# A change to a kernel

A Trainium2 kernel in raw Bass. Each change is traced through the code before it is run; then its result is given, and at the end why.

## The inputs

From the reference program:

~~~python
D_MODEL = 1024
BATCH = 1
SEQ = 256
DEPTH = 2
DEC_BATCH = 8
DEC_SEQ = 1
PAST_LEN = 2048
PAGE_SIZE = 128
HD_A = 64
H_A = D_MODEL // HD_A
D_A = H_A * HD_A
W_LORA = 64
A_LORA = 64
G_LORA = 128
A_COLS = 3 * D_A + W_LORA + A_LORA + G_LORA
RWKV_GN_EPS = 6.4e-4
HD_B = 128
H_B = D_MODEL // HD_B
D_B = H_B * HD_B
CONV_W = 4
GDN_CHUNK = 64
B_COLS = 4 * D_B + 2 * H_B
IN_COLS = A_COLS + B_COLS + 2 * D_MODEL
D_FF = 2816
N_SUB = 3
FFN_RES = 0.5
RMS_EPS = 1e-6
kernel_name = 'hybrid_rwkv7_gdn_macaron_decoder_step'
_drawn_inputs = setup_inputs
def setup_inputs(seed: int = 0) -> dict:
    key = jax.random.key(seed)
    ks = jax.random.split(key, 40)
    f32 = jnp.float32
    def nrm(k, shape, s):
        return jax.random.normal(k, shape, f32) * s
    def uni(k, shape, lo, hi):
        return jax.random.uniform(k, shape, f32, minval=lo, maxval=hi)
    return {
        'x_prompt': nrm(ks[0], (BATCH, SEQ, D_MODEL), 1.0),
        'x_sample': nrm(ks[1], (DEC_BATCH, DEC_SEQ, D_MODEL), 1.0),
        'c_prompt': nrm(ks[2], (BATCH, D_MODEL), 1.0),
        'c_sample': nrm(ks[3], (DEC_BATCH, D_MODEL), 1.0),
        'state_rwkv_shift': nrm(ks[4], (DEPTH, DEC_BATCH, A_COLS), 1.0),
        'state_rwkv_wkv': nrm(ks[5], (DEPTH, DEC_BATCH, H_A, HD_A, HD_A), 0.1),
        'state_gdn_conv': nrm(ks[6], (DEPTH, DEC_BATCH, CONV_W - 1, 3 * D_B), 0.5),
        'state_gdn_ssm': nrm(ks[7], (DEPTH, DEC_BATCH, H_B, HD_B, HD_B), 0.05),
        'w_ada': nrm(ks[8], (DEPTH, D_MODEL, 3 * N_SUB * D_MODEL), 0.5 * D_MODEL ** -0.5),
        'b_ada': nrm(ks[9], (DEPTH, 3 * N_SUB * D_MODEL), 0.02),
        'norm_pre': 1.0 + nrm(ks[10], (DEPTH, N_SUB, D_MODEL), 0.1),
        'norm_post': 1.0 + nrm(ks[11], (DEPTH, N_SUB, D_MODEL), 0.1),
        'ffn_up': nrm(ks[12], (DEPTH, 2, D_MODEL, 2 * D_FF), D_MODEL ** -0.5),
        'ffn_down': nrm(ks[13], (DEPTH, 2, D_FF, D_MODEL), D_FF ** -0.5),
        'w_in': nrm(ks[14], (DEPTH, D_MODEL, IN_COLS), D_MODEL ** -0.5),
        'w_out': nrm(ks[15], (DEPTH, D_MODEL, D_MODEL), D_MODEL ** -0.5),
        'rwkv_mu': uni(ks[16], (DEPTH, A_COLS), 0.0, 1.0),
        'rwkv_w0': uni(ks[17], (DEPTH, D_A), -6.0, -1.0),
        'rwkv_w2': nrm(ks[18], (DEPTH, W_LORA, D_A), 0.5 * W_LORA ** -0.5),
        'rwkv_a0': nrm(ks[19], (DEPTH, D_A), 0.1),
        'rwkv_a2': nrm(ks[20], (DEPTH, A_LORA, D_A), A_LORA ** -0.5),
        'rwkv_g2': nrm(ks[21], (DEPTH, G_LORA, D_A), G_LORA ** -0.5),
        'rwkv_k_k': 0.85 + nrm(ks[22], (DEPTH, D_A), 0.05),
        'rwkv_k_a': 1.0 + nrm(ks[23], (DEPTH, D_A), 0.05),
        'rwkv_r_k': nrm(ks[24], (DEPTH, H_A, HD_A), 0.1),
        'rwkv_ln_w': 1.0 + nrm(ks[25], (DEPTH, D_A), 0.1),
        'rwkv_ln_b': nrm(ks[26], (DEPTH, D_A), 0.02),
        'gdn_conv': nrm(ks[27], (DEPTH, CONV_W, 3 * D_B), CONV_W ** -0.5),
        'gdn_a_log': jnp.log(uni(ks[28], (DEPTH, H_B), 1.0, 16.0)),
        'gdn_dt_bias': jnp.log(jnp.expm1(uni(ks[29], (DEPTH, H_B), 0.001, 0.1))),
        'gdn_norm_w': 1.0 + nrm(ks[30], (DEPTH, HD_B), 0.1),
    }
def setup_inputs(seed=0):
    import zlib
    import numpy as np
    out = dict(_drawn_inputs(seed))
    spreads = {}
    factors = {'rwkv_ln_b': 8.0}
    for name, (base, spread) in spreads.items():
        noise = np.random.default_rng([zlib.crc32(name.encode()), seed]).standard_normal(out[name].shape)
        drawn = base * np.exp(spread * noise) if base else spread * noise
        out[name] = __import__('jax').numpy.asarray(drawn.astype(out[name].dtype))
    for name, factor in factors.items():
        out[name] = (out[name] * factor).astype(out[name].dtype)
    return out
~~~

## The kernel

This version passes the check below. Parts that the changes do not touch are left out, as marked.

~~~python
import itertools
from contextlib import ExitStack
import concourse.bass as bass
from concourse import mybir
F32, F32R = mybir.dt.float32, mybir.dt.float32r
ALU = mybir.AluOpType
ACT = mybir.ActivationFunctionType
AX_X = mybir.AxisListType.X
P = 128
DEPTH, D = 2, 1024
NT = D // P
NPR, NS = 256, 8
T = NPR + NS
C = 64
NC = NPR // C
NROW = NS + 1
H_A, HD_A = 16, 64
H_B, HD_B = 8, 128
# ... lines 19 to 21 left out
Q_TILES = Q_COLS // P
# ... lines 23 to 41 left out
UNITS = 16
HALVES = (slice(0, 64), slice(64, 128))
LN_EXP, SILU_TANH, SIGMOID = "natural_log_exp_and_others", "silu_and_others", "sigmoid_and_others"
TURNS = 76
PREP0, CONV0, SEQ0, MOUT, LAST_AT = 5, 28, 42, 54, 55
# ... lines 47 to 50 left out
class Signal:
    def __init__(self, sem, step=1):
        self.sem, self.step = sem, step
# ... lines 54 to 58 left out
    def one(self):
        self.posted += 1
        return self.step
    def all(self):
        return self.nth(self.posted)
    def next(self, eng, n=1):
        self.taken[id(eng)] = self.taken.get(id(eng), 0) + n
        return self.at(self.taken[id(eng)])
    def at(self, n):
        return self.nth(self.base + n)
    def nth(self, n):
        assert n > 0
        return self.step * n
def ffn_pieces(l, i_ffn, turn):
    if l or turn >= (FT + 6, ADA_LATE * (ADA_UNITS + 1))[i_ffn]:
        return 0
    return 2 if i_ffn == 0 and turn in (1, 3) else 1
def ffn_units(l, i_ffn, turn):
    first = sum(ffn_pieces(l, i_ffn, t) for t in range(turn))
    return sum(n % (ADA_UNITS + 1) < ADA_UNITS for n in range(first, first + ffn_pieces(l, i_ffn, turn)))
# ... lines 79 to 81 left out
TILES = [("in", 24), ("in", 25)]
TILES += [("in", b + j) for j in range(NT) for b in (NT, 0, 2 * NT)]
TILES += [("in", A_TILES + b + n) for n in range(H_B) for b in (0, NT, 2 * NT)]
# ... lines 85 to 92 stand in the diff
    for l in range(DEPTH):
        units = ada_units(0, ADA_FIRST, ADA_FFN) if l == 0 else []
        for t in range(FT):
# ... lines 96 to 104 left out
        if l + 1 < DEPTH:
            units += ada_units(l + 1, 0, ADA_FFN)
        first, piece = len(plan), 0
        for t in range(TURNS):
            plan += [(l, *k) for k in TILES[t:t + 1] if t > 1] or [(l, *k) for k in TILES[0:2] if t == 0]
# ... lines 110 to 123 left out
def ring_slots(plan, in_mixing):
    ended, count = [-1] * RING, [0] * RING
    slot, before, nth_load = [], [], []
# ... lines 127 to 139 left out
def build(nc, I, O):
    ctx = ExitStack()
    with ctx:
# ... lines 143 to 150 left out
        def signal(name, step=1):
            s = Signal(ctx.enter_context(nc.semaphore(name)), step)
            signals.append(s)
            return s
# ... lines 155 to 159 left out
        masks = sb("masks", 2, 64)
        level = sb("level", 2, 32)
# ... lines 162 to 166 left out
        xT = sb("xT", NT, T)
# ... lines 168 to 174 left out
        QK, HI_AT, ZG, WORK = A_TILES * T, A_TILES * T + Q_TILES * (T + 3), 15384, 21720
# ... lines 176 to 190 left out
        qk = part(big, QK, Q_TILES, T + 3)
# ... lines 192 to 213 left out
        last = part(big, ZG + 4160, 6, P)
        unit_rs_t = part(big, ZG + 5696, 2, T)
        g_lt = part(big, WORK, UNITS, C)
        g_at = part(big, WORK + 1024, UNITS, C)
        g_kbe = part(big, WORK + 2048, 2, H_B, HD_B)
# ... lines 219 to 243 left out
        g_states = (part(big, 20 * T, H_B, HD_B), part(big, 12 * T, H_B, HD_B))
# ... lines 245 to 257 left out
        rs = sb("rs", T)
        pcol = sb("pcol", 3 * P)
        ncol = sb("ncol", NT + A_TILES)
        modv = sb("modv", ADA_TILES, NROW)
        mod_a = sb("mod_a", 3 * NT, NROW)
# ... lines 263 to 272 left out
        ends = svx[:, 0:498]
# ... lines 274 to 293 left out
        banks = [ctx.enter_context(nc.psum_tensor(f"bank{n}", [P, 512], F32)) for n in range(8)]
# ... lines 295 to 301 left out
        lin_done = signal("lin_done")
        hi_ready = signal("hi_ready")
# ... lines 304 to 310 stand in the diff
        edge_tr = signal("edge_tr")
        c_ready = signal("c_ready")
# ... lines 313 to 315 left out
        pool_done = signal("pool_done")
        ada_evicted = signal("ada_evicted")
        ada_sum = signal("ada_sum")
        ada_taken = signal("ada_taken")
        sq_ready = signal("sq_ready")
        ss_done = signal("ss_done")
        rs_ready = signal("rs_ready")
        scaled = signal("scaled")
# ... lines 324 to 332 left out
        st_out = signal("st_out", 16)
# ... lines 334 to 361 left out
        gw_pe = signal("gw_pe")
# ... lines 363 to 397 left out
        lora_in, g2_in = signal("lora_in", 16), signal("g2_in", 16)
# ... lines 399 to 409 left out
        ends_taken = signal("ends_taken")
# ... lines 411 to 436 left out
        act_chain = signal("act_chain")
        dve_chain = signal("dve_chain")
# ... lines 439 to 441 left out
        def bm(ap, n):
            return ap.unsqueeze(1).to_broadcast([ap.shape[0], n, ap.shape[1]])
# ... lines 444 to 462 left out
        def gather(act, run):
# ... lines 464 to 470 left out
            for rows, cols, part_of in blocks():
                act.dma_start(lt_blocks[part_of, :, :].rearrange("u s t -> s u t"), lt[rows, :, cols]).then_inc(block_in.sem, block_in.one())
# ... lines 473 to 551 left out
        def invert_dve(dve, run, s):
# ... lines 553 to 555 left out
            if s % 2 == 0:
                by = level[:, n - 4, :].rearrange("p (a t) -> p a t", t=1 << n).unsqueeze(1).to_broadcast([P, UNITS, 32 >> n, 1 << n])
                dve.tensor_tensor(level_cols(x_b, n, 0), level_bank(2, n), by, ALU.mult).then_inc(inv_x.sem, inv_x.one())
# ... lines 559 to 566 left out
            dve.scalar_tensor_tensor(into, level_bank(3, 4), upper[:, n - 4:n - 3], tt_1, ALU.mult, ALU.add).then_inc(inv_t.sem, inv_t.one())
# ... lines 568 to 574 left out
        slot, before, nth_load = ring_slots(plan, in_mixing)
        where = {key: n for n, key in enumerate(plan)}
# ... lines 577 to 584 left out
        def loaded(eng, n):
            eng.wait_ge(w_in_slot[slot[n]].sem, w_in_slot[slot[n]].nth(nth_load[n]))
# ... lines 587 to 593 left out
        def low(dve, m):
            n, (kt, cols) = where[splits[m]], tile_size(*splits[m][1:])
            size = kt * cols
            dve.wait_ge(hi_ready.sem, hi_ready.nth(m + 1))
# ... lines 598 to 603 left out
        with nc.Block() as block:
            @block.sync
            def _(sp):
                sp.dma_start(c_rows[0:8, :], I["c_prompt"].rearrange("b (j f) -> (b j) f", f=P)).then_inc(c_in.sem, c_in.one())
                sp.dma_start(c_rows[8:72, :], I["c_sample"].rearrange("b (j f) -> (b j) f", f=P)).then_inc(c_in.sem, c_in.one())
                sp.dma_start(x_rows[:, :, :], I["x_prompt"][0].rearrange("(a p) f -> p a f", p=P)).then_inc(x_in.sem, x_in.one())
                sp.dma_start(xs_rows[0:64, :], I["x_sample"].rearrange("b a (j f) -> (b a j) f", f=P)).then_inc(x_in.sem, x_in.one())
            @block.gpsimd
            def _(pool):
# ... lines 613 to 618 left out
                pool.affine_select(out=ident[:, :], in_=ident[:, :], pattern=[[-1, P]], base=0, channel_multiplier=1,
                                   compare_op=ALU.not_equal, fill=1.0).then_inc(pool_done.sem, pool_done.one())
# ... lines 621 to 625 left out
                pool.memset(mean_all[:, :], 1.0 / D).then_inc(pool_done.sem, pool_done.one())
# ... lines 627 to 649 left out
                pool.memset(level[64:128, 0, 0:1], -1.0).then_inc(pool_done.sem, pool_done.one())
            @block.tensor
            def _(pe):
                pe.wait_ge(pool_done.sem, pool_done.nth(1))
# ... lines 654 to 664 left out
            def _(dve):
                dve.wait_ge(pool_done.sem, pool_done.nth(1))
                dve.tensor_tensor(ident64[:, :], ident[:, 0:64], ident[:, 64:128], ALU.add)
                dve.memset(q_decay[:, :], 0.0)
                dve.memset(ysel[:, :], 0.0).then_inc(dve_chain.sem, dve_chain.one())
                dve.wait_ge(dve_chain.sem, dve_chain.all())
                for g in range(4):
# ... lines 672 to 675 left out
                    dve.tensor_copy(ysel[q, NS * g:NS * g + NS], ident[q, 32 * g:32 * g + NS]).then_inc(dve_chain.sem, dve_chain.one())
                    dve.wait_ge(dve_chain.sem, dve_chain.all())
# ... lines 678 to 681 left out
            def _(sp):
                def k_tiles(w, m, c0, n):
                    return w[m, :, c0:c0 + n].rearrange("(k p) n -> p k n", p=P)
                def load(n):
# ... lines 686 to 688 left out
                    if before[n] >= 0:
                        sp.wait_ge(lin_done.sem, lin_done.nth(before[n] + 1))
# ... lines 691 to 695 left out
                    elif kind in ("up0", "up1"):
                        src = k_tiles(I["ffn_up"][:, int(kind[2])], m, (t % 2) * D_FF + t // 2 * P, P)
                    elif kind in ("down0", "down1"):
                        k0, o = DOWN[t % 3][0], t // 3
                        src = I["ffn_down"][m, int(kind[4])][k0 * P:(k0 + kt) * P, o * P:(o + 1) * P].rearrange(
                            "(k p) n -> p k n", p=P)
                    elif kind == "out":
                        src = k_tiles(I["w_out"], m, P * t, P)
# ... lines 704 to 709 stand in the diff
                        sp.wait_ge(lin_done.sem, done((lora_layer, "down0", 3 * NT - 1)))
# ... lines 711 to 716 stand in the diff
                def _(pe):
                    def mm(out, lhsT, rhs, start=True, stop=True):
                        return pe.matmul(out, lhsT, rhs, start=start, stop=stop)
                    def weights(key):
                        m, n = split_no[key], where[key]
                        kt, cols = tile_size(*key[1:])
                        pe.wait_ge(lo_ready.sem, lo_ready.nth(m + 1))
# ... lines 724 to 743 left out
                    def ada_piece():
                        b, u = divmod(next(pe_piece), ADA_UNITS + 1)
                        if u == ADA_UNITS:
                            pe.wait_ge(ada_evicted.sem, ada_evicted.nth(b + 1))
# ... lines 748 to 752 left out
                        if u == 0 and b:
                            pe.wait_ge(ada_taken.sem, ada_taken.nth(b))
# ... lines 755 to 778 left out
                    def ffn(i_ffn):
                        for t in range(FT):
# ... lines 781 to 788 left out
                            if i_ffn == 1 and t % 2 and t // 2 < H_B:
                                n = t // 2
                                rows, e = slice(32 * (n % 4), 32 * (n % 4) + NS), n // 4
# ... lines 792 to 811 left out
                        if l == 0:
                            pe.wait_ge(ada_taken.sem, ada_taken.nth((ADA_FFN, ADA_MIX + ADA_FFN)[i_ffn]))
                        mean_square()
                    out_base = (0, NT + PROJ + NT)
                    if l == 0:
                        pe.wait_ge(sel_ready.sem, sel_ready.next(pe))
                        pe.wait_ge(pool_done.sem, pool_done.nth(2))
# ... lines 819 to 840 left out
                    def loras(s):
                        if s == 0:
                            pe.wait_ge(lora_x.sem, lora_x.next(pe))
                            pe.wait_ge(lora_in.sem, lora_in.nth(2 * (l + 1)))
# ... lines 845 to 940 left out
                    def samples(s):
# ... lines 942 to 966 left out
                        if s == 10:
                            pe.wait_ge(ys_ready.sem, ys_ready.next(pe))
                            if l == 0:
                                pe.wait_ge(ada_taken.sem, ada_taken.nth(ADA_MIX + ADA_FFN - ADA_LATE))
                            else:
                                pe.wait_ge(ada_taken.sem, ada_taken.nth(len(ada)))
# ... lines 973 to 978 left out
                        if s == 12:
                            pe.wait_ge(s_act.sem, s_act.at(3))
                            mm(banks[7][:, 64:128], ones_half[:, :], rs[:, 0:64]).then_inc(s_pe.sem, s_pe.one())
# ... lines 982 to 987 left out
                    def row_scalars():
                        pe.wait_ge(rows_ready.sem, rows_ready.next(pe))
                        pe.wait_ge(ends_taken.sem, ends_taken.at(1))
# ... lines 991 to 1000 left out
                    def group_norm(j, s):
# ... lines 1002 to 1008 left out
                            mm(out[:, 0:NPR], centre[:, :], pa[:, j, 0:NPR]).then_inc(gn_mean.sem, gn_mean.one())
                        if s == 1:
# ... lines 1011 to 1017 stand in the diff
                            mm(banks[4][:, NPR:2 * NPR], lora_g2[j], pa[:, 25, 0:NPR]).then_inc(gn_gate.sem, gn_gate.one())
                    def head(n, s):
# ... lines 1020 to 1027 left out
                        if s == 1:
# ... lines 1029 to 1033 left out
                            for c in range(NC):
                                hf, cp = HALVES[c % 2], c // 2
# ... lines 1036 to 1040 left out
                            else:
                                pe.wait_ge(ends_taken.sem, ends_taken.at(1))
# ... lines 1043 to 1047 left out
                    for t in range(TURNS):
# ... lines 1049 to 1060 left out
                        if t == LAST_AT:
# ... lines 1062 to 1072 left out
                        if t - SAMP0 < 7:
                            samples(t - SAMP0)
                        ada_pieces(mix_pieces(l, t))
# ... lines 1076 to 1086 stand in the diff
                                pe.wait_ge(sg_taken.sem, sg_taken.at(1))
                            if 2 * cp + g == 2:
                                pe.wait_ge(qk_taken.sem, qk_taken.at(1))
                            for n in range(4 * g, 4 * g + 4):
                                for hf in HALVES:
                                    i = mm(banks[(4, 5, 6, 0)[2 * cp + g]][hf, (n % 4) * P:(n % 4 + 1) * P],
                                           g_lt[hf, 2 * n + cp, :], g_bv(hf, cp, n))
                            i.then_inc(gw_pe.sem, gw_pe.one())
                    def attend(c):
                        hf, cp = HALVES[c % 2], c // 2
                        for n in range(H_B):
                            vn = g_vn[hf, n, :] if c else g_bv(hf, 0, n)
                            i = mm(banks[5 + n // 4][:, (n % 4) * P:(n % 4 + 1) * P], g_kd(hf, cp, n), vn)
# ... lines 1100 to 1111 stand in the diff
                        for n in range(H_B):
                            g, e = n % 4, n // 4
                            rows = slice(32 * g, 32 * g + NS)
                            mm(banks[3][rows, e * P:(e + 1) * P], qk[:, 16 + n, 259:267], ident[:, :])
                            i = mm(banks[3][rows, 256 + e * P:256 + (e + 1) * P], qk[:, 8 + n, 259:267], ident[:, :])
# ... lines 1117 to 1124 left out
                    def post_sum(c):
# ... lines 1126 to 1128 left out
                        elif c < NC:
# ... lines 1130 to 1136 left out
                    for c in range(1, NC):
# ... lines 1138 to 1142 left out
                        hf, cp = HALVES[c % 2], c // 2
# ... lines 1144 to 1169 left out
                def _(act):
                    def row_load(dst, src):
                        act.dma_start(dst, src).then_inc(rows_in.sem, rows_in.one())
                    def tiles(ap):
                        return ap.rearrange("(j f) -> j f", f=P)
                    def load_parameters(m):
# ... lines 1176 to 1192 left out
                        act.dma_start(O["sample_gdn_conv"][m, :, 0:2, :], I["state_gdn_conv"][m, :, 1:3, :]).then_inc(st_out.sem, st_out.one())
                    def ada_piece():
# ... lines 1195 to 1199 left out
                        elif u == ADA_UNITS:
                            act.wait_ge(ada_sum.sem, ada_sum.nth(b + 1))
                            act.copy(modv[:, 4 * ada[b][1]:4 * ada[b][1] + 4, :],
                                     banks[7][:, 256:256 + 4 * NROW].rearrange("p (m r) -> p m r", m=4)).then_inc(ada_taken.sem, ada_taken.one())
# ... lines 1204 to 1211 left out
                    def square_input(start=False):
                        for j in range(NT):
                            if j == 0 or not start:
                                act.wait_ge(x_ready.sem, x_ready.next(act))
                            act.activation(h[:, j, :], xT[:, j, :], ACT.Square).then_inc(sq_ready.sem, sq_ready.one())
                    def enter(sub, hi):
                        for j in range(NT + 1):
                            if j < NT:
                                act.wait_ge(scaled.sem, scaled.next(act))
                                act.activation(h[:, j, 0:NPR], h[:, j, 0:NPR], ACT.Identity, bias=modv[:, 3 * NT * sub + j, 0:1],
                                               scale=mod_a[:, NT * sub + j, 0:1]).then_inc(act_chain.sem, act_chain.one())
                                affine = act_chain.all()
                            if j:
                                act.wait_ge(act_chain.sem, before_it)
                                act.copy(hi[:, j - 1, :], h[:, j - 1, :]).then_inc(cut_ready.sem, cut_ready.one())
                            before_it = affine
                    def normalise(bank=7):
                        act.wait_ge(ss_done.sem, ss_done.next(act))
                        rsqrt(rs[:, :], banks[bank][:, 0:T], 1.0, 0).then_inc(rs_ready.sem, rs_ready.one())
                        act.wait_ge(rs_ready.sem, rs_ready.all())
                    def leave(o, bank, key, sub, square, scale=1.0):
                        act.wait_ge(lin_done.sem, done((l, *key)))
                        act.activation(square, bank[:, 0:T], ACT.Square, scale=scale).then_inc(sq_ready.sem, sq_ready.one())
                        act.activation(y[:, o, 0:NPR], bank[:, 0:NPR], ACT.Copy, scale=mod_g[:, NT * sub + o, 0:1])
                        act.copy(y[:, o, NPR:T], bank[:, NPR:T]).then_inc(out_taken.sem, out_taken.one())
                    def ffn(i_ffn):
                        enter(2 * i_ffn, hi_ffn)
                        act.preload_act_table_set(SILU_TANH)
                        for t in range(FT):
# ... lines 1241 to 1251 left out
                            if i_ffn == 1 and l + 1 < DEPTH and t == 2:
# ... lines 1253 to 1265 left out
                    if l == 0:
                        act.preload_act_table_set(SILU_TANH)
                        load_parameters(0)
                        act.wait_ge(pool_done.sem, pool_done.nth(2))
# ... lines 1270 to 1275 stand in the diff
                            act.copy(xT[:, j:j + 4, a * P:(a + 1) * P], banks[n][:, :].rearrange("p (j t) -> p j t", j=4))
                        act.copy(xT[:, :, NPR:T], banks[5][:, 0:64].rearrange("p (b j) -> p j b", j=NT)).then_inc(x_ready.sem, x_ready.one())
                        square_input(True)
# ... lines 1279 to 1287 stand in the diff
                    for m in range(0 if l else 2):
                        high(act, m)
# ... lines 1290 to 1294 left out
                    def dense(t):
                        k, (kind, i) = t, TILES[t]
# ... lines 1297 to 1303 left out
                        elif k < A_TILES + Q_TILES:
                            if k == A_TILES:
                                act.wait_ge(pads.sem, pads.next(act))
                            act.copy(qk[:, i - A_TILES, 3:T + 3], src)
                            o = act.copy(ends_q[:, :, i - A_TILES], bank[:, NPR - 3:T])
                        elif kind == "ab":
                            o = act.copy(abr[0:8, i, :], bank[0:8, 0:T])
                        elif i < NT:
                            o = act.copy(zs[:, i, :], src)
                        else:
                            if i == NT:
# ... lines 1315 to 1320 stand in the diff
                        for j in (2 * s, 2 * s + 1):
                            for g, bias in enumerate((w0, a0)):
                                act.wait_ge(lora_done.sem, lora_done.at(2 * j + g + 1))
                                act.activation(qk[:, NT * g + j, 3:T + 3], banks[2 + 2 * (j % 2) + g][:, 0:T], ACT.Sigmoid,
# ... lines 1325 to 1350 left out
                    def conv_tap(m):
# ... lines 1352 to 1357 left out
                        act.activation(conv_acc[m], qk[:, i, 0:NPR], ACT.Copy, scale=convw[:, 0, i:i + 1]).then_inc(conv_tapped.sem, conv_tapped.one())
                    def conv_silu(m):
                        i = NT * (m % 3) + m // 3
                        act.wait_ge(conv_ready.sem, conv_ready.at(m + 1))
                        act.activation(qk[:, i, 3:NPR + 3], conv_acc[m], ACT.Silu).then_inc(conv_done.sem, conv_done.one())
# ... lines 1363 to 1372 left out
                    def last_state():
# ... lines 1374 to 1376 left out
                        for g in range(2):
                            act.dma_start(O["prompt_rwkv_wkv"][l, 0].rearrange("(j g) v k -> g v j k", g=2)[g],
                                          ws_a[64 * g:64 * g + 64, :, :]).then_inc(st_out.sem, st_out.one())
                        act.dma_start(pa[:, 2 * NT:3 * NT, 0:P], I["rwkv_g2"][l].rearrange("p (j f) -> p j f", f=P)).then_inc(g2_in.sem, g2_in.one())
                    def ends_out():
                        act.wait_ge(ends_tr.sem, ends_tr.next(act))
                        act.wait_ge(mo_taken.sem, mo_taken.at(1))
# ... lines 1384 to 1401 stand in the diff
                            act.wait_ge(samp_silu.sem, samp_silu.next(act))
                        else:
                            act.wait_ge(unit_ss.sem, unit_ss.at(n))
                        act.activation(unit_t, qk[:, n:n + NT + 1:NT, 3:T + 3], ACT.Square).then_inc(unit_sq.sem, unit_sq.one())
# ... lines 1406 to 1414 left out
                    def rows(s):
# ... lines 1416 to 1463 left out
                    def samples(s):
# ... lines 1465 to 1478 left out
                        if s == 11:
                            act.wait_ge(s_pe.sem, s_pe.at(4))
                            act.activation(rs[:, 0:64], banks[7][:, 0:64], ACT.Square).then_inc(s_act.sem, s_act.one())
                        if s == 12:
                            act.wait_ge(s_pe.sem, s_pe.at(5))
                            rsqrt(rs[:, 64:128], banks[7][:, 64:128], 1.0 / HD_A, 2).then_inc(s_act.sem, s_act.one())
# ... lines 1485 to 1493 left out
                    for t in range(TURNS):
# ... lines 1495 to 1530 left out
                        if t == CONV0 + Q_TILES:
                            act.wait_ge(samp_conv.sem, samp_conv.next(act))
                            act.activation(qk[:, :, NPR + 3:T + 3], convs, ACT.Silu).then_inc(samp_silu.sem, samp_silu.one())
# ... lines 1534 to 1558 left out
                    act.wait_ge(lin_done.sem, done((l, *TILES[PROJ - 1])))
# ... lines 1560 to 1566 left out
                    act.wait_ge(inv_t.sem, inv_t.at(6))
                    see_state(0)
                    see_state(1)
# ... lines 1570 to 1576 stand in the diff
                        if c and c < NC:
                            act.wait_ge(post_ss.sem, post_ss.at(c))
                        act.activation(post_t[c][1], src, ACT.Square).then_inc(post_sq.sem, post_sq.one())
                        return act.copy(y[:, :, post_cols[c]], src)
                    def post_scale(c):
                        act.wait_ge(post_ss.sem, post_ss.at(c + 1))
                        if c and c < NC:
                            act.wait_ge(scaled.sem, scaled.at(2 * NT + c))
                        bank = banks[3 if c < NC else 1][:, 0:512 if c < NC else 64]
                        rsqrt(post_t[c][0], bank.rearrange("p (n t) -> p n t", n=H_B), 1.0 / HD_B, 0).then_inc(post_rs.sem, post_rs.one())
                    def post_cut(c):
                        act.wait_ge(scaled.sem, scaled.next(act))
# ... lines 1589 to 1610 left out
                    act.dma_start(O["prompt_gdn_ssm"][l, 0].rearrange("h k v -> k h v"), g_states[(NC - 1) % 2][:, :, :]).then_inc(st_out.sem, st_out.one())
                    act.wait_ge(merged.sem, merged.at(NC + 1))
                    load_samples(samp_both, sa_in)
                    def state_piece(t):
                        n, even = t // 2 - 1, t % 2 == 0
                        if t and even and n < H_B:
                            act.wait_ge(s2_done.sem, s2_done.at(n + 1))
                            act.dma_start(sample_state(O["sample_gdn_ssm"][l], n), gs_kept[n % 3]).then_inc(gk_out[n % 3].sem, gk_out[n % 3].one())
# ... lines 1619 to 1637 left out
                    act.wait_ge(st_out.sem, st_out.all())
                @block.vector
                def _(dve):
                    def tt(out, a, b, op=ALU.mult):
                        return dve.tensor_tensor(out, a, b, op)
                    def stt(out, a, s, b, op0, op1):
                        return dve.scalar_tensor_tensor(out, a, s, b, op0, op1)
                    def take_parameters():
# ... lines 1646 to 1653 left out
                        dve.tensor_scalar(ncol[:, 0:NT], k_a, -1.0, 1.0, ALU.mult, ALU.add)
                        dve.tensor_scalar(ncol[:, NT:NT + A_TILES], mu, -1.0, 1.0, ALU.mult, ALU.add)
                        tt(shp[:, :, :], shp[:, :, :], bc(mu, NS)).then_inc(dve_chain.sem, dve_chain.one())
                        dve.wait_ge(dve_chain.sem, dve_chain.all())
                    def conditioning(first, last):
                        dve.wait_ge(ada_taken.sem, ada_taken.nth(ada.index((l, last - 1)) + 1))
                        m = slice(4 * first, 4 * last)
                        tt(modv[:, m, :], modv[:, m, :], bc(bada[:, m], NROW), ALU.add).then_inc(dve_chain.sem, dve_chain.one())
                        dve.wait_ge(dve_chain.sem, dve_chain.all())
                    def scales(s):
                        sub, m = slice(NT * s, NT * (s + 1)), 3 * NT * s
                        stt(mod_a[:, sub, :], modv[:, m + NT:m + 2 * NT, :], 1.0, bc(npre[:, sub], NROW), ALU.add, ALU.mult).then_inc(dve_chain.sem, dve_chain.one())
                        dve.wait_ge(dve_chain.sem, dve_chain.all())
                    def gate_of(s):
                        sub, m = slice(NT * s, NT * (s + 1)), 3 * NT * s
# ... lines 1669 to 1684 stand in the diff
                                tt(h_lo[:, n, :], h[:, n, :], hi[:, n, :].bitcast(F32), ALU.subtract).then_inc(h_ready.sem, h_ready.one())
                    def sub_out(s):
                        dve.wait_ge(out_taken.sem, out_taken.at((NT, NT + PROJ + NT, NT + PROJ + 2 * NT)[s]))
                        ys = y[:, :, NPR:T]
                        tt(ys, ys, mod_g[:, NT * s:NT * (s + 1), 1:NROW]).then_inc(dve_chain.sem, dve_chain.one())
                        dve.wait_ge(dve_chain.sem, dve_chain.all())
                        dve.wait_ge(rs_ready.sem, rs_ready.next(dve))
                        for j in range(NT + 1):
                            if j < NT:
                                tt(y[:, j, :], y[:, j, :], rs[:, :]).then_inc(dve_chain.sem, dve_chain.one())
                                normed = dve_chain.all()
                            if j:
                                dve.wait_ge(dve_chain.sem, before_it)
                                tt(xT[:, j - 1, :], xT[:, j - 1, :], y[:, j - 1, :], ALU.add).then_inc(x_ready.sem, x_ready.one())
                            before_it = normed
                    def next_layer():
                        dve.wait_ge(ada_taken.sem, ada_taken.nth(ada.index((l + 1, ADA_FFN - 1)) + 1))
                        m = slice(0, 4 * ADA_FFN)
                        tt(modv[:, m, :], modv[:, m, :], bc(bada[:, m], NROW), ALU.add).then_inc(dve_chain.sem, dve_chain.one())
                        dve.wait_ge(dve_chain.sem, dve_chain.all())
# ... lines 1705 to 1707 left out
                    def ffn(i_ffn):
                        sub_in(2 * i_ffn, hi_ffn)
                        for t in range(FT):
# ... lines 1711 to 1718 left out
                            tt(hid, hid, banks[2 + t % 2][:, 0:T]).then_inc(dve_chain.sem, dve_chain.one())
                            dve.wait_ge(dve_chain.sem, dve_chain.all())
                            dve.tensor_copy(hid_hi[:, t, :], hid).then_inc(dve_chain.sem, dve_chain.one())
                            dve.wait_ge(dve_chain.sem, dve_chain.all())
# ... lines 1723 to 1731 left out
                        if i_ffn == 1 and l + 1 < DEPTH:
                            take_parameters()
# ... lines 1734 to 1739 stand in the diff
                    for m in range(0 if l else 2):
                        low(dve, m)
                    ffn(0)
# ... lines 1743 to 1749 stand in the diff
                        for n in range(2):
                            i = dve.tensor_scalar(upper[:, n:n + 1], upper[:, n:n + 1], 0.5 ** (4 + n), 1.0, ALU.mult, ALU.add)
                        i.then_inc(dve_chain.sem, dve_chain.one())
                        dve.wait_ge(dve_chain.sem, dve_chain.all())
                    def settle(i):
                        i.then_inc(dve_chain.sem, dve_chain.one())
                        dve.wait_ge(dve_chain.sem, dve_chain.all())
                    def dense(t):
                        k, (kind, i) = t, TILES[t]
                        ahead(dve, low, (l, kind, i))
                        if k < A_TILES:
                            dve.wait_ge(out_taken.sem, out_taken.at(NT + k + 1))
                            stt(pa[:, i, 1:NPR], banks[k % 2][:, 0:NPR - 1], mu[:, i:i + 1], pa[:, i, 1:NPR], ALU.mult,
# ... lines 1763 to 1767 left out
                    def prep(j, s):
                        r, k, v = (pa[:, NT * n + j, 0:NPR] for n in range(3))
                        if s == 0:
# ... lines 1771 to 1774 left out
                            dve.tensor_tensor_scan(gc_i, carry[:, 0:NPR], sw[j], 0.0, ALU.mult, ALU.add).then_inc(scanned.sem, scanned.one())
# ... lines 1776 to 1839 left out
                    def rows(s):
# ... lines 1841 to 1852 left out
                        if s == 1:
                            dve.wait_ge(gdn_rows_a.sem, gdn_rows_a.next(dve))
                            dve.wait_ge(ends_taken.sem, ends_taken.at(1))
                            dve.memset(banks[5][:, 64:72], 0.0)
                            dve.tensor_copy(q_decay[0:8, NS:2 * NS], row[6][:, NPR:T])
                            stt(row[7], row[6], -1.0, row[1], ALU.mult, ALU.mult).then_inc(rows_ready.sem, rows_ready.one())
# ... lines 1859 to 1870 left out
                    def head(n, s):
                        if s == 0:
# ... lines 1873 to 1877 left out
                            for c in range(NC):
                                hf, cp = HALVES[c % 2], c // 2
# ... lines 1880 to 2034 left out
                    for c in range(NC):
                        hf, cp = HALVES[c % 2], c // 2
# ... lines 2037 to 2166 left out
~~~

## The check

Each version is built for the chip and then run in the instruction-level simulator with its race detector on. The run must end, and the outputs must be finite and agree with the reference within bounds. A version can fail by a data race, a semaphore race, a deadlock, NaN or inf, wrong values, a read of memory that it has not written, or a refusal by the build. The simulator fills memory that was never written with NaN and refuses most reads of bytes that still belong to an earlier tile.

## Change 1, to the kernel above

~~~diff
--- before.py
+++ after.py
@@ -85,8 +85,8 @@
 TILES += [("ab", 0), ("ab", 1)] + [("zg", n) for n in range(3 * NT)]
 def mix_pieces(l, turn):
     if l == 0:
-        return 1 if turn < 75 else 0
-    return 1 if turn % 2 == 0 or turn in (1, 3) else 0
+        return 1 if turn != 1 else 0
+    return 1 if turn % 2 == 0 or turn in (3, 5) else 0
 def weight_plan():
     plan = ada_units(0, 0, ADA_FIRST)
     in_mixing = set()
@@ -304,7 +304,7 @@
         lo_ready = signal("lo_ready")
         lora_done = signal("lora_done")
         rows_in = signal("rows_in", 16)
-        masks_in = signal("masks_in", 16)
+        side_out = signal("side_out", 16)
         tr_done = signal("tr_done")
         cols_ready = signal("cols_ready")
         x_ready = signal("x_ready")
@@ -704,6 +704,18 @@
                     else:
                         src = k_tiles(I["w_in"], m, {"in": 0, "ab": AB_COL, "zg": Z_COL}[kind] + cols * t, cols)
                     sp.dma_start(ring[:, slot[n], 0:kt * cols].rearrange("p (k n) -> p k n", k=kt), src).then_inc(into.sem, into.one())
+                def ends(m):
+                    sp.wait_ge(ends_taken.sem, ends_taken.nth(m + 1))
+                    for dst, rows, n in ((O["prompt_rwkv_shift"][m].rearrange("b (j f) -> (b j) f", f=P), 26, 0),
+                                         (O["sample_rwkv_shift"][m, 0:4].rearrange("b (j f) -> (b j) f", f=P), 104, 1),
+                                         (O["sample_rwkv_shift"][m, 4:8].rearrange("b (j f) -> (b j) f", f=P), 104, 2),
+                                         (O["prompt_gdn_conv"][m, 0].rearrange("i (j f) -> (i j) f", f=P), 72, 3)):
+                        sp.dma_start(dst, last[0:rows, n, :]).then_inc(side_out.sem, side_out.one())
+                    for n in range(2):
+                        for b in range(4):
+                            sp.dma_start(O["sample_gdn_conv"][m, 4 * n + b, 2].rearrange("(j f) -> j f", f=P),
+                                         last[24 * b:24 * b + 24, 4 + n, :]).then_inc(side_out.sem, side_out.one())
+                ends_layer = 0
                 lora_layer = 0
                 for n in sorted(range(len(plan)), key=lambda n: before[n]):
                     if lora_layer < DEPTH and before[n] >= where[(lora_layer, "down0", 3 * NT - 1)]:
@@ -711,6 +723,9 @@
                         for name, rows in (("w2", HALVES[0]), ("a2", HALVES[1])):
                             sp.dma_start(lora_w2a2[rows, :], I["rwkv_" + name][lora_layer]).then_inc(lora_in.sem, lora_in.one())
                         lora_layer += 1
+                    if ends_layer < DEPTH and before[n] >= where[(ends_layer, *TILES[LAST_AT + 2])]:
+                        ends(ends_layer)
+                        ends_layer += 1
                     load(n)
             for l in range(DEPTH):
                 @block.tensor
@@ -1011,7 +1026,7 @@
                             pe.wait_ge(gn_sq.sem, gn_sq.at(j + 1))
                             mm(out[:, NPR:2 * NPR], ones_half[:, :], gn_square).then_inc(gn_sum.sem, gn_sum.one())
                             if j == 0:
-                                pe.wait_ge(g2_in.sem, g2_in.next(pe))
+                                pe.wait_ge(g2_in.sem, g2_in.nth(3 + l))
                             else:
                                 pe.wait_ge(gn_out.sem, gn_out.at(j))
                             pe.wait_ge(gdn_dve.sem, gdn_dve.at(min(H_B, GN0 + j - HEAD0)))
@@ -1076,11 +1091,13 @@
                     pe.wait_ge(inv_t.sem, inv_t.at(6))
                     pe.wait_ge(inv_c.sem, inv_c.at(3))
                     pe.wait_ge(out_taken.sem, out_taken.at(NT + PROJ))
-                    for c in range(1, NC):
-                        hf, cp = HALVES[c % 2], c // 2
+                    for chunks in ((1, 2), (3,)):
                         for n in range(H_B):
-                            i = mm(banks[c][:, n * C:(n + 1) * C], g_kbe[hf, cp, n, :], g_lt[hf, 2 * n + cp, :])
-                        i.then_inc(gw_pe.sem, gw_pe.one())
+                            for c in chunks:
+                                hf, cp = HALVES[c % 2], c // 2
+                                i = mm(banks[c][:, n * C:(n + 1) * C], g_kbe[hf, cp, n, :], g_lt[hf, 2 * n + cp, :])
+                                if n == H_B - 1:
+                                    i.then_inc(gw_pe.sem, gw_pe.one())
                     for cp in range(2):
                         for g in range(2):
                             if 2 * cp + g == 1:
@@ -1100,12 +1117,12 @@
                         i.then_inc(gc_sp.sem, gc_sp.one())
                         if c:
                             pe.wait_ge(gc_yc.sem, gc_yc.at(c))
+                        y_c = [banks[4][:, n * C:(n + 1) * C] for n in range(H_B)]
+                        for n in range(H_B if c else 0):
+                            mm(y_c[n], g_states[(c - 1) % 2][:, n, :], qk[:, n, 3 + c * C:3 + (c + 1) * C], True, False)
                         for n in range(H_B):
                             vn = g_vn[hf, n, :] if c else g_bv(hf, 0, n)
-                            out = banks[4][:, n * C:(n + 1) * C]
-                            if c:
-                                mm(out, g_states[(c - 1) % 2][:, n, :], qk[:, n, 3 + c * C:3 + (c + 1) * C], True, False)
-                            i = mm(out, vn, g_at[hf, 2 * n + cp, :], c == 0, True)
+                            i = mm(y_c[n], vn, g_at[hf, 2 * n + cp, :], c == 0, True)
                         i.then_inc(gc_y.sem, gc_y.one())
                     def sample_rows():
                         pe.wait_ge(zeroed.sem, zeroed.next(pe))
@@ -1270,6 +1287,9 @@
                         act.wait_ge(edge_tr.sem, edge_tr.nth(1))
                         act.activation(c32[:, :, 0:NROW], banks[6][:, 0:72].rearrange("p (r j) -> p j r", j=NT), ACT.Silu).then_inc(c_ready.sem, c_ready.one())
                         act.preload_act_table_set(LN_EXP)
+                        act.wait_ge(pool_done.sem, pool_done.nth(3))
+                        act.dma_start(masks[64:128, :, :], masks[0:64, :, :]).then_inc(g2_in.sem, g2_in.one())
+                        act.dma_start(level[64:128, :, :], level[0:64, :, :]).then_inc(g2_in.sem, g2_in.one())
                         act.wait_ge(edge_tr.sem, edge_tr.nth(2))
                         for n in range(4):
                             a, j = n // 2, 4 * (n % 2)
@@ -1279,9 +1299,6 @@
                         ada_pieces(ADA_UNITS)
                         normalise(0)
                         ada_pieces(ADA_FIRST * (ADA_UNITS + 1) - ADA_UNITS)
-                        act.wait_ge(pool_done.sem, pool_done.nth(3))
-                        act.dma_start(masks[64:128, :, :], masks[0:64, :, :]).then_inc(masks_in.sem, masks_in.one())
-                        act.dma_start(level[64:128, :, :], level[0:64, :, :]).then_inc(masks_in.sem, masks_in.one())
                     else:
                         square_input()
                         normalise()
@@ -1315,6 +1332,7 @@
                                 act.wait_ge(y_done.sem, y_done.at(NC))
                             if i == NT + 7:
                                 act.wait_ge(st_out.sem, st_out.all())
+                                act.wait_ge(side_out.sem, side_out.nth(12 * (l + 1)))
                             o = act.copy(gates[:, i - NT, :], src)
                         o.then_inc(out_taken.sem, out_taken.one())
                     def loras(s):
@@ -1384,18 +1402,6 @@
                         for n, (_, count) in enumerate(LAST):
                             i = act.copy(last[0:count, n, :], banks[5 + n // 4][0:count, (n % 4) * P:(n % 4 + 1) * P])
                         i.then_inc(ends_taken.sem, ends_taken.one())
-                        act.wait_ge(ends_taken.sem, ends_taken.all())
-                        LO = ((O["prompt_rwkv_shift"][l].rearrange("b (j f) -> (b j) f", f=P), 26, 0),
-                              (O["sample_rwkv_shift"][l, 0:4].rearrange("b (j f) -> (b j) f", f=P), 104, 1),
-                              (O["sample_rwkv_shift"][l, 4:8].rearrange("b (j f) -> (b j) f", f=P), 104, 2),
-                              (O["prompt_gdn_conv"][l, 0].rearrange("i (j f) -> (i j) f", f=P), 72, 3))
-                        for dst, rows, n in LO:
-                            act.dma_start(dst, last[0:rows, n, :]).then_inc(st_out.sem, st_out.one())
-                        for n in range(2):
-                            for b in range(4):
-                                act.dma_start(
-                                    O["sample_gdn_conv"][l, 4 * n + b, 2].rearrange("(j f) -> j f", f=P),
-                                    last[24 * b:24 * b + 24, 4 + n, :]).then_inc(st_out.sem, st_out.one())
                     def unit_square(n):
                         if n == 0:
                             act.wait_ge(conv_done.sem, conv_done.at(Q_TILES))
@@ -1570,7 +1576,7 @@
                     act.wait_ge(s_pe.sem, s_pe.at(3))
                     see_state(2)
                     for c in range(1, NC):
-                        act.wait_ge(gw_pe.sem, gw_pe.at(c))
+                        act.wait_ge(gw_pe.sem, gw_pe.at(max(2, c)))
                         act.copy(wt[:, c, :, :].rearrange("p n t -> p (n t)"), banks[c][:, :]).then_inc(gw_act.sem, gw_act.one())
                     def post_square(c, bank):
                         src = bank.rearrange("p (n t) -> p n t", n=H_B)
@@ -1669,16 +1675,26 @@
                         stt(mod_g[:, sub, :], modv[:, m + 2 * NT:m + 3 * NT, :], FFN_RES,
                             bc(npost[:, sub], NROW), ALU.mult, ALU.mult).then_inc(dve_chain.sem, dve_chain.one())
                         dve.wait_ge(dve_chain.sem, dve_chain.all())
+                    def scaled_x(j):
+                        tt(h[:, j, 0:NPR], xT[:, j, 0:NPR], rs[:, 0:NPR]).then_inc(scaled.sem, scaled.one())
+                    def first_scales():
+                        dve.wait_ge(rs_ready.sem, rs_ready.next(dve))
+                        tt(h[:, :, NPR:T], xT[:, :, NPR:T], bm(rs[:, NPR:T], NT)).then_inc(dve_chain.sem, dve_chain.one())
+                        for j in range(NT):
+                            scaled_x(j)
                     def sub_in(s, hi):
-                        dve.wait_ge(rs_ready.sem, rs_ready.next(dve))
+                        begun = l == 0 and s == 0
                         hs, shift = h[:, :, NPR:T], modv[:, 3 * NT * s:3 * NT * s + NT, 1:NROW]
-                        for a, b, op in ((xT[:, :, NPR:T], bm(rs[:, NPR:T], NT), ALU.mult), (hs, mod_a[:, NT * s:NT * (s + 1), 1:NROW], ALU.mult),
-                                         (hs, shift, ALU.add)):
-                            tt(hs, a, b, op).then_inc(dve_chain.sem, dve_chain.one())
+                        if not begun:
+                            dve.wait_ge(rs_ready.sem, rs_ready.next(dve))
+                            tt(hs, xT[:, :, NPR:T], bm(rs[:, NPR:T], NT)).then_inc(dve_chain.sem, dve_chain.one())
+                        dve.wait_ge(dve_chain.sem, dve_chain.all())
+                        for b, op in ((mod_a[:, NT * s:NT * (s + 1), 1:NROW], ALU.mult), (shift, ALU.add)):
+                            tt(hs, hs, b, op).then_inc(dve_chain.sem, dve_chain.one())
                             dve.wait_ge(dve_chain.sem, dve_chain.all())
                         for j in range(NT + BEHIND):
-                            if j < NT:
-                                tt(h[:, j, 0:NPR], xT[:, j, 0:NPR], rs[:, 0:NPR]).then_inc(scaled.sem, scaled.one())
+                            if j < NT and not begun:
+                                scaled_x(j)
                             if j >= BEHIND:
                                 n = j - BEHIND
                                 dve.wait_ge(cut_ready.sem, cut_ready.next(dve))
@@ -1734,6 +1750,7 @@
                             next_layer()
                         sub_out(2 * i_ffn)
                     if l == 0:
+                        first_scales()
                         take_parameters()
                         conditioning(0, ADA_FIRST)
                         scales(0)
@@ -1743,7 +1760,7 @@
                     sub_in(1, hi_in)
                     if l == 0:
                         dve.wait_ge(pool_done.sem, pool_done.nth(3))
-                        dve.wait_ge(masks_in.sem, masks_in.next(dve, 2))
+                        dve.wait_ge(g2_in.sem, g2_in.nth(2))
                         stt(centre[:, :], ones_half[:, :], -1.0 / HD_A, ident[:, :], ALU.mult, ALU.add)
                         dve.tensor_reduce(upper[:, :], level[:, :, :], AX_X, ALU.add).then_inc(dve_chain.sem, dve_chain.one())
                         dve.wait_ge(dve_chain.sem, dve_chain.all())
~~~

### Trace

1. Hunks in order.
 - `mix_pieces`: layer 0 skips turn 1 and gains turn 75; layer 1 swaps odd turns 1 and 3 for 3 and 5.
 - Semaphore `masks_in` goes, `side_out` (step 16) comes.
 - SP gains `ends(m)`: 12 DMAs out of `last`, placed in the load loop.
 - PE waits `g2_in.nth(3 + l)` for the g2 load.
 - Chunks 1 and 2 of the `g_kbe` products interleave over banks 1 and 2.
 - `attend`: all eight state products into bank 4 are issued before the eight `vn` products.
 - ACT issues the mask DMAs earlier, counted on `g2_in`, waits `side_out` at `i == NT + 7`, and loses its own DMAs of `last`.
 - ACT waits `gw_pe.at(max(2, c))`.
 - DVE gains `first_scales`, run before `take_parameters`; `sub_in` skips that work when `l == 0 and s == 0`.
 - DVE waits `g2_in.nth(2)`.

2. `mix_pieces` counts. Layer 0 before: turns 0..74, 75 pieces. After: 0 and 2..75, again 75, as `TURNS = 76`. Layer 1 before: 38 even turns + 2 = 40; after: 38 + 2 = 40. PE and ACT visibly share block indices through `ada_evicted`, `ada_sum` and `ada_taken`. The plan code and the bank use at turn 75 are left out, so only the totals are confirmed.

3. Is `ends` ordered against the writer of `last`? ACT posts `ends_taken` once per layer, on the last copy; SP waits `nth(m + 1)`, 1 then 2. ACT instructions complete in its strict FIFO, so all six slots are written. DMAs per layer: 4 + 2*4 = 12. ACT waits `side_out.nth(12 * (l + 1))`, 192 then 384, which are the full sums. The overwriter is `gates`: `last` starts at ZG+4160; if `gates` starts at ZG + 8*264 = ZG+2112, its tile 7 covers ZG+3960..4224 and is the first to overlap. The wait sits at exactly that tile. The removed `ends_taken.all()` wait served only the DMAs that moved.

4. Can SP block the ring? `TILES[57]` is ("zg", 5), since ab tiles are 50 and 51 and zg starts at 52. `ends` comes before the first load with `before >= where[tile 57]`. ACT needs it at zg 15, index 67. Loads with smaller `before` were issued already, and `last` is produced around turn 55. Later FFN loads exist in layer 1, so `ends(1)` is reached. The exact ACT turn of `ends_out` is left out; no cycle appears in the printed lines.

5. `g2_in`: masks give 32; DVE waits 32. The layer 0 g2 load gives 48 and PE waits `nth(3)` = 48; layer 1 gives 64 and waits `nth(4)`. Might the g2 load help meet DVE's 32 while a mask DMA is in flight? It is issued in `last_state`, a product of the mixing, while DVE's mask wait stands before DVE's mixing work. Its exact waits are left out; the printed lines show no early issue. `pool_done.nth(3)` still precedes the mask DMAs.

6. `gw_pe`: at n = 7, c = 1 posts 1, c = 2 posts 2; then c = 3 posts 3. ACT waits 2, 2, 3. Chunk 1 uses rows 64:128 into bank 1, chunk 2 rows 0:64 into bank 2. Different row tiles may overlap, but they write different banks. Later counts stay the same.

7. `attend`, bank 4. `y_c[n]` is columns 64n..64n+63, all in one bank of 512 fp32 = 2 KiB, 128 partitions. For c = 1: n = 0 is written with start True and its bits are set; n = 1 with start True then clears the written bits of the whole bank. The Trainium skill's PSUM page states that a `first_mm` matmul clears bits over the full 2 KiB bank in the quadrants written, and that a later matmul without it overwrites where the bit is clear. After n = 7 only columns 448..511 have their bits set. The second loop runs with `c == 0` = False as start, so heads 0..6 overwrite the state product and only head 7 adds. The old order finished each n before the next start. For c = 0 there is only one start product per head, which is harmless. So on a chip chunks 1..3 lose the inter-chunk term for seven of eight heads: finite wrong values.

8. `first_scales`: what does `scaled` promise its waiter? ACT's `enter` does `act.wait_ge(scaled.sem, scaled.next(act))` and then an Identity activation with `bias=modv[:, 3 * NT * sub + j, 0:1]` and `scale=mod_a[:, NT * sub + j, 0:1]`. Before, DVE ran `take_parameters`, `conditioning(0, ADA_FIRST)` and `scales(0)`, each ended by a `dve_chain` wait, and only then `sub_in` posted `scaled`; that post covered `modv` and `mod_a`. Now `first_scales` posts all eight `scaled` right after `rs_ready`, ahead of those writers.

9. Does another ACT wait cover it? After `normalise(0)` ACT runs its remaining `ada_pieces` (waits on PE sums), the two `high(act, m)`, then `ffn(0)`, whose first line is `enter(0, hi_ffn)`. DVE's `conditioning` waits for ACT's last `ada_taken`, so it starts only when ACT is already free to move towards `enter`. `low` on DVE comes after `scales(0)`, but it consumes `hi_ready`; ACT is the producer there. The body of `high` is left out; no printed wait makes ACT observe DVE's `scales(0)`. So ACT's read of `modv` races with the in-place `tt(modv...)`, and its read of `mod_a` with the `stt` that writes it.

10. The same early post exposes the sample columns. `act.copy(hi[:, j - 1, :], h[:, j - 1, :])` reads all T columns, 256..263 included. DVE still applies `mod_a` and `shift` to `h[:, :, NPR:T]` inside `sub_in`, after `scaled` was posted. ACT's copy waits only on `act_chain`. This is a second unordered pair. In later subs `begun` is False and `scaled_x` follows both sample operations, so they stay ordered.

11. Within DVE the move is sound: `sub_in` waits `dve_chain.all()` before touching `hs`, and `rs_ready.next` is taken once either way. `h` was free, since the norm sum behind `rs_ready` had read the squares.

12. Weighing. Two faults stand: the unordered accesses of steps 8 to 10 at the very first `enter`, and the cleared written bits of step 7 in layer 0's mixing. The first is met earlier, and a race detector that follows semaphores sees it whatever the timing of the values. The forecast is a data race between ACT's `enter` and DVE's modulation work; were that hidden by an unseen wait, the fault in bank 4 would follow.

Verdict before the run: it fails with a data race (chance of passing: 3 in 100).

### Result

The version failed with a data race.

~~~text
RaceCondition: Single-core race (core 0)
READ(modv) without proper synchronization with prior op WRITE(modv) which is DVE instruction #42, but this READ is only synchronized with DVE instructions through #25.
Prior Instruction I-12168 : DVE TensorTensor wait:S[ada_taken]>=4 out=[dt.float32@modv_set:[[648, 128], [1, 144]]] in=[dt.float32@modv_set:[[648, 128], [1, 144]], dt.float32@pcol_set:[[384, 128], [1, 16], [0, 9]]] op=AluOpType.add  update:S[dve_chain]++1
Current Instruction I-9884 : ACT Activation wait:S[scaled]>=1 out=[dt.float32@h_set:[[2112, 128], [1, 256]]] in=[dt.float32@h_set:[[2112, 128], [1, 256]], dt.float32@modv_set:[[648, 128], [1, 1]], dt.float32@mod_a_set:[[216, 128], [1, 1]], 0] func=ActivationFunctionType.Identity  update:S[act_chain]++1
~~~

## Trying a fix

Steps 8 to 10 hold: DVE #42 is `conditioning`'s add into `modv`, and ACT's `scaled` >= 1 covers DVE only through #25. The eighth `scaled` must follow modulation, and `enter` must wait for it. Step 7's cleared bits need one opening start.

~~~diff
--- before.py
+++ after.py
@@ -1120,5 +1120,5 @@
                         y_c = [banks[4][:, n * C:(n + 1) * C] for n in range(H_B)]
                         for n in range(H_B if c else 0):
-                            mm(y_c[n], g_states[(c - 1) % 2][:, n, :], qk[:, n, 3 + c * C:3 + (c + 1) * C], True, False)
+                            mm(y_c[n], g_states[(c - 1) % 2][:, n, :], qk[:, n, 3 + c * C:3 + (c + 1) * C], n == 0, False)
                         for n in range(H_B):
                             vn = g_vn[hf, n, :] if c else g_bv(hf, 0, n)
@@ -1233,4 +1233,6 @@
                             act.activation(h[:, j, :], xT[:, j, :], ACT.Square).then_inc(sq_ready.sem, sq_ready.one())
                     def enter(sub, hi):
+                        if l == 0 and sub == 0:
+                            act.wait_ge(scaled.sem, scaled.at(NT))
                         for j in range(NT + 1):
                             if j < NT:
@@ -1681,5 +1683,5 @@
                         dve.wait_ge(rs_ready.sem, rs_ready.next(dve))
                         tt(h[:, :, NPR:T], xT[:, :, NPR:T], bm(rs[:, NPR:T], NT)).then_inc(dve_chain.sem, dve_chain.one())
-                        for j in range(NT):
+                        for j in range(NT - 1):
                             scaled_x(j)
                     def sub_in(s, hi):
@@ -1693,4 +1695,6 @@
                             tt(hs, hs, b, op).then_inc(dve_chain.sem, dve_chain.one())
                             dve.wait_ge(dve_chain.sem, dve_chain.all())
+                        if begun:
+                            scaled_x(NT - 1)
                         for j in range(NT + BEHIND):
                             if j < NT and not begun:
~~~

The eighth `scaled` now follows `scales(0)` and both sample updates, before any `cut_ready` wait, so `enter` neither races nor deadlocks. Still eight posts, so later counts hold. In bank 4 head 0 clears the bits, heads 1 to 7 overwrite, then all eight `vn` products add. Remaining risk: the moved `ends` DMAs, the shared `g2_in` and the piece at turn 75 rest partly on left-out lines that this run may reach for the first time. Chance of passing: 77 in 100.

The patched version stopped with an error in the simulator.

~~~text
RuntimeError: I-7584: start=False matmul into bank4 outside an open accumulation group in that PSUM bank (none started, already stopped, or the data belongs to another group): missing start=True?
~~~

### A second try, on top of the first

The first cause and its `scaled` cure stand: the `modv` race is gone, and the second fault now shows. The first patch fell short in bank 4. The message names a `start=False` matmul outside an open group. With `n == 0` as start, head 0 alone opens a group; heads 1 to 7 write other 64-column ranges without a start, the likely place of I-7584. Overwriting through clear bits may suit the chip, but this check wants each range opened. Giving all eight a start brings back step 7: each clears the bank's bits before the earlier heads' `vn` products. So the change's hoisted loop is itself the fault. With a start of its own, each head needs its `vn` product before the next head's start. Only that hoist is undone; `y_c` stays.

~~~diff
--- before.py
+++ after.py
@@ -1119,8 +1119,8 @@
                             pe.wait_ge(gc_yc.sem, gc_yc.at(c))
                         y_c = [banks[4][:, n * C:(n + 1) * C] for n in range(H_B)]
-                        for n in range(H_B if c else 0):
-                            mm(y_c[n], g_states[(c - 1) % 2][:, n, :], qk[:, n, 3 + c * C:3 + (c + 1) * C], n == 0, False)
                         for n in range(H_B):
                             vn = g_vn[hf, n, :] if c else g_bv(hf, 0, n)
+                            if c:
+                                mm(y_c[n], g_states[(c - 1) % 2][:, n, :], qk[:, n, 3 + c * C:3 + (c + 1) * C], True, False)
                             i = mm(y_c[n], vn, g_at[hf, 2 * n + cp, :], c == 0, True)
                         i.then_inc(gc_y.sem, gc_y.one())
~~~

Each head's state product opens its range and the `vn` product closes it before the next start clears the bank's bits, which is the sequence of the version that passed. Waits and the one `gc_y` post per chunk keep their counts, so no new ordering arises. What remains open lies after this point, among it layer 1's `ends` DMAs on SP, its `side_out` wait, and layer 1's `g2_in` wait at 64. Their printed counts agree, so passing is the likelier outcome. Chance of passing: 86 in 100.

The patched version passed the check.

The patched version passed; it was not run on a chip. The race is cured: the eighth `scaled` follows the modulation. ACT gives up starting `enter` on one post. In `attend` the safe pairing returns, but the hoist is given up. The second cause's "the change's hoisted loop is itself the fault" is false, and its "this check wants each range opened" does not follow: the message speaks of a group in the bank, not of a range. By that wording one group over bank 4, stopped only by head 7's `vn` product, should keep the hoist.

## Why change 1 failed

The deciding rule comes from the message: the read must be synchronised with DVE instructions through the write itself (#42), not only through #25. Before the change the first `scaled` post came from `sub_in`, behind the `dve_chain` waits of `conditioning`, `scales(0)` and the sample-column operations.

A chip would be exposed too: the Trainium skill's architecture overview says engines run in parallel and order only through semaphores, so ACT could use a bias or scale not yet final (not run).

Bank 4 is a second fault. A start clears the written bits of the whole bank in the quadrants written, here all 128 partitions, so no head may start while another head's sum is still open. The first patch gave the bank one start at `n == 0` but left `True` as the stop of every `vn` product. By these flags head 0's `vn` product closes the group, and head 1's comes with `start=False` after it, which fits the message's "already stopped"; the message does not say which matmul I-7584 is. The Trainium skill's PSUM page states that the stop flag has no observable effect on hardware, so the first patch had already cured step 7's fault for a chip, and in bank 4 the second patch only satisfies the simulator's tracking of groups. Before the change each head's start and stop stood together.

The trace in hindsight. The forecast was right. Step 8 decided it, by seeing that `scaled` no longer stood behind the writers; step 9 named the exact `modv` pair. The sums recount: 75 and 40 pieces, 192 and 384 for `side_out`, 48 and 64 for `g2_in`, tile 57 as ("zg", 5). Step 3's address of `gates` is a guess, and steps 2, 4 and 5 lean on left-out lines. The result settles step 9's doubt about an unseen wait. Step 10's sample-column pair is not named by the message; the same repair orders it. Step 7's wrong values were not run: the first version stopped at the race, and the first patch changed the starts and stopped on a group error instead.

To carry over. When the producer's first step is hoisted ahead of other preparation, list everything the consumer reads after waiting on that step's semaphore, and check that each writer still comes before the post that the consumer waits for, or is covered by another wait. When matmuls sharing a PSUM bank are regrouped, check that no later start clears the bits of a sum still open, and move the stop flags together with the start flags.
